# A change to a kernel

A Trainium2 kernel in raw Bass. Each change is traced through the code before it is run; then its result is given, and at the end why.

## The inputs

From the reference program:

~~~python
D_MODEL = 1024
BATCH = 1
SEQ = 512
DEPTH = 1
HEAD_DIM = 64
H_A = 8
H_B = 8
G_B = 2
R_B = H_B // G_B
H_TOT = H_A + H_B
D_A = H_A * HEAD_DIM
D_B = H_B * HEAD_DIM
D_MIX = D_A + D_B
D_KV_B = G_B * HEAD_DIM
DILATED = ((128, 1), (512, 4), (2048, 16))
CMP_LEN = 32
CMP_STRIDE = 16
CMP_HIDDEN = 256
SLC_BLOCK = 64
SLC_TOPK = 16
SLC_LOCAL = 2
WIN = 512
N_BUCKETS = 32
MAX_DIST = 2048
BLOCK_Q = 128
LN_EPS = 1e-5
NEG = -1e30
ALPHA = (2 * DEPTH) ** 0.25
BETA = (8 * DEPTH) ** -0.25
IN_SIZES = (D_A, D_A, D_A, D_A, D_B, 6 * D_KV_B, 3 * H_B, D_B)
IN_OFFSETS = tuple(int(v) for v in np.cumsum(IN_SIZES)[:-1])
D_IN = sum(IN_SIZES)
kernel_name = 'hymba_dilated_nsa_deepnorm_adaln'
_drawn_inputs = setup_inputs
def setup_inputs(seed: int = 0) -> dict:
    key = jax.random.key(seed)
    ks = jax.random.split(key, 12)
    f32 = jnp.float32
    col_scale = jnp.concatenate([
        jnp.ones(2 * D_A, f32), jnp.full((D_A,), BETA, f32), jnp.ones(D_A + D_B, f32),
        jnp.tile(jnp.repeat(jnp.array([1.0, BETA], f32), D_KV_B), 3),
        jnp.ones(3 * H_B + D_B, f32)])
    return {
        'x': jax.random.normal(ks[0], (BATCH, SEQ, D_MODEL), f32),
        'c': jax.random.normal(ks[1], (BATCH, D_MODEL), f32),
        'w_in': jax.random.normal(ks[2], (DEPTH, D_MODEL, D_IN), f32) * D_MODEL ** -0.5 * col_scale,
        'w_out': jax.random.normal(ks[3], (DEPTH, D_MIX, D_MODEL), f32) * D_MIX ** -0.5 * BETA,
        'cmp_pe': 0.02 * jax.random.normal(ks[4], (DEPTH, 2, CMP_LEN, HEAD_DIM), f32),
        'cmp_w1': jax.random.normal(ks[5], (DEPTH, 2, CMP_LEN * HEAD_DIM, CMP_HIDDEN), f32) * (CMP_LEN * HEAD_DIM) ** -0.5,
        'cmp_w2': jax.random.normal(ks[6], (DEPTH, 2, CMP_HIDDEN, HEAD_DIM), f32) * CMP_HIDDEN ** -0.5,
        'w_ada': jax.random.normal(ks[7], (DEPTH, D_MODEL, 3 * D_MODEL), f32) * 0.1 * D_MODEL ** -0.5,
        'b_ada': 0.01 * jax.random.normal(ks[8], (DEPTH, 3 * D_MODEL), f32),
        'ln_g': 1.0 + 0.01 * jax.random.normal(ks[9], (DEPTH, D_MODEL), f32),
        'ln_b': 0.01 * jax.random.normal(ks[10], (DEPTH, D_MODEL), f32),
        'rel_bias': 0.1 * jax.random.normal(ks[11], (N_BUCKETS, H_TOT), f32),
    }
def setup_inputs(seed=0):
    import zlib
    import numpy as np
    out = dict(_drawn_inputs(seed))
    spreads = {}
    factors = {'c': 2.878,
     'cmp_pe': 8.0,
     'cmp_w1': 4.375,
     'cmp_w2': 3.263,
     'w_ada': 2.789,
     'b_ada': 8.0,
     'ln_g': 5.688,
     'ln_b': 5.839,
     'rel_bias': 8.0}
    for name, (base, spread) in spreads.items():
        noise = np.random.default_rng([zlib.crc32(name.encode()), seed]).standard_normal(out[name].shape)
        drawn = base * np.exp(spread * noise) if base else spread * noise
        out[name] = __import__('jax').numpy.asarray(drawn.astype(out[name].dtype))
    for name, factor in factors.items():
        out[name] = (out[name] * factor).astype(out[name].dtype)
    return out
~~~

## The kernel

This version passes the check below. Parts that the changes do not touch are left out, as marked.

~~~python
from contextlib import ExitStack
import numpy as np
import concourse.bass as bass
from concourse import mybir
F32 = mybir.dt.float32
F32R = mybir.dt.float32r
ACT = mybir.ActivationFunctionType
ALU = mybir.AluOpType
AX = mybir.AxisListType
P = 128
SEQ = 512
D = 1024
NT = SEQ // P
KT = D // P
HD = 64
H_A = H_B = 8
N_B = 32
MAX_DIST = 2048
DILATED = ((128, 1), (512, 4), (2048, 16))
CMP_LEN, CMP_STRIDE, CMP_HID = 32, 16, 256
N_CMP = SEQ // CMP_STRIDE - 1
ALPHA = 2.0 ** 0.25
LN_EPS = 1e-5
BIG = 1e30
QA, KA, VA, ZA, QB, KVB, GB, ZB = 0, 512, 1024, 1536, 2048, 2560, 3328, 3352
W1ST = GB + 24 - KVB
PAIRS = 8
CW = 384
RAWC = 2 * W1ST
NRAW = 3
STORES = (2, 0, 1, 3)
DVE_LAST = (2, 1, 3)
POOL_COLS = (D, 448)
TROW = 640
CHUNKS = (
# ... lines 36 to 44 left out
TILES = [t for _, ts in CHUNKS for t in ts]
TILE = {t: n for n, t in enumerate(TILES)}
def units_of(c):
    if c < 4:
        return [("cmp", c, 0, 0, 0)] + [("att", c, h, br, i) for h in range(2) for br in range(2) for i in range(NT)]
    return [("att", c, h, 0, i) for h in range(2) for i in range(NT)]
LAG_T = 3
LAG_V = 5
N_PT = 3
UNITS = [u for c in range(PAIRS) for u in units_of(c)]
NU = len(UNITS)
UBASE = [sum(len(units_of(b)) for b in range(c)) for c in range(PAIRS + 1)]
GROUP = []
for _n, _u in enumerate(UNITS):
    GROUP.append(0 if _n == 0 else GROUP[-1] + (_u[0] == "cmp" or _u[4] == 0))
def evac_on_act(n):
    return UNITS[n][0] == "cmp" or UNITS[n][4] in (0, 3)
def group_last(m):
    return m + 1 == NU or GROUP[m + 1] != GROUP[m]
def evacs(n, on_act):
    return sum(evac_on_act(m) == on_act for m in range(n + 1))
def iters(s):
    return 6 if s == 0 else len(units_of(s - 1))
def quantum(s, j):
    return 3 * j / iters(s), 3 * (j + 1) / iters(s)
def ended(s, j, lag):
    j -= lag
    while j < 0:
        s -= 1
        if s < 0:
            return []
        j += iters(s)
    if s >= PAIRS:
        return []
    a, b = quantum(s, j)
    return [3 * s + e for e in range(3) if a <= e + 1 - 1e-3 < b]
WO = (4, 5, 6, 0, 1, 7, 2, 3)
N_EARLY = 5
SCALE_AT = {(7, 0): 0, (7, 2): 1, (7, 3): 2, (7, 5): 3, (7, 6): 4, (8, 1): 5, (8, 2): 6, (8, 4): 7}
OUT_PAIRS = (0, 1, 2, 4, 5, 3, 6, 7)
SPARE = {(4, 7): ("gate", 0), (4, 11): ("gate", 1), (5, 2): ("out", 0), (5, 6): ("out", 1), (6, 2): ("out", 2),
         (6, 7): ("out", 3), (7, 7): ("out", 4), (8, 3): ("out", 5), (8, 7): ("out", 6)}
AFTER = {(s, j + 1) if j + 1 < iters(s) else (s + 1, 0): v for (s, j), v in SPARE.items()}
def plan(s):
    n = iters(s)
    if s == 0:
        return [(1, ("ch", 1, 0)), (4, ("ch", 1, 1))]
    if s <= 6:
        p = [(n // 4, ("ch", s + 1, 0)), (3 * n // 4, ("ch", s + 1, 1))]
        if s <= 3:
            p += [(n // 4 + 2 + 3 * m, ("gate", 3 * (s - 1) + m, 0)) for m in range(3)]
        return sorted(p)
    if s == 7:
        return [(1 + 2 * q, ("wo", q, 0)) for q in range(3)]
    return [(0, ("wo", 3, 0)), (0, ("wo", 4, 0)), (2, ("wo", 5, 0)), (3, ("wo", 6, 0)), (5, ("wo", 7, 0))]
def at_iter(s, j):
    return [u for k, u in plan(s) if k == j]
RAW = [("p1", g, 0) for g in range(4)] + [("ch", 0, 0), ("ch", 0, 1)]
RAW += [("w1", 0, 0), ("w1", 0, 1), ("ch", 1, 0), ("w1", 0, 2), ("w1", 1, 0), ("ch", 1, 1), ("w1", 1, 1), ("w1", 1, 2)]
RAW += [u for s in range(1, PAIRS + 1) for _, u in plan(s)]
RAWI = {u: n for n, u in enumerate(RAW)}
RAWD = {"p1": 1, "ch": 3, "w1": 1, "gate": 1, "wo": 1}
W1PARTS = ((0, 6), (6, 12), (12, 16))
def raw_count(n):
    return sum(16 * RAWD[RAW[m][0]] for m in range(n % NRAW, n + 1, NRAW))
def split_no(u):
    return {"p1": u[1], "ch": 4 + 2 * u[1] + u[2], "wo": 20 + u[1]}[u[0]]
def build(nc, x, c_in, w_in, w_out, cmp_pe, cmp_w1, cmp_w2, w_ada, b_ada, ln_g, ln_b, rel_bias, consts, scratch, out):
    with ExitStack() as ctx:
        def sb(name, cols, dt=F32, parts=P):
            return ctx.enter_context(nc.sbuf_tensor(name, [parts, cols], dt))
        def sem(name):
            return ctx.enter_context(nc.semaphore(name))
        with nc.sbuf_tensor("x_tok", [P, 2 * KT * W1ST], F32) as x_tok_t:
            x_tok = [x_tok_t[:, (h + 1) * KT * W1ST - NT * 512:(h + 1) * KT * W1ST]
                     .rearrange("p (t d) -> p t d", t=NT) for h in range(2)]
        w_hi = sb("w_hi", KT * W1ST, F32R)
        w_lo = sb("w_lo", KT * W1ST, F32R)
        raw = sb("raw", NRAW * RAWC)
        with nc.sbuf_tensor("y_rows", [P, 2 * NT * D], F32) as y_rows:
# ... lines 125 to 127 left out
        with nc.sbuf_tensor("ada", [P, 2 * 4096], F32) as ada_t:
            ada = ada_t[:, :].rearrange("p (b s k f) -> p b s k f", b=2, s=2, k=KT)
        with nc.sbuf_tensor("z", [P, NT * D], F32) as z:
# ... lines 131 to 139 left out
        with nc.sbuf_tensor("os", [P, NT * D], F32) as os_:
# ... lines 141 to 144 left out
        tmp = sb("tmp", 512)
# ... lines 146 to 152 left out
        acc = sb("acc", 512)
        ident = sb("ident", P)
        flip = sb("flip", P)
        ones = sb("ones", P)
# ... lines 157 to 165 left out
        gates = small[:, 104:200]
# ... lines 167 to 176 left out
        hiv = h_hi[:, :].rearrange("p (k t) -> p k t", k=KT)
        lov = h_lo[:, :].rearrange("p (k t) -> p k t", k=KT)
        xT = os_[:, :].rearrange("p (k t) -> p k t", k=KT)
        bt = os_[:, 0:2 * 16 * 62].rearrange("p (v k n) -> p v k n", v=2, k=16)
        OS = os_[:, :].rearrange("p (t d) -> p t d", t=NT)
        Z = z[:, :].rearrange("p (t d) -> p t d", t=NT)
        K = kk[:, :].rearrange("p (s a l t) -> p s a l t", s=2, a=2, l=2)
        QS = qs[:, :].rearrange("p (s h t) -> p s h t", s=2, h=2)
        VB = vb[:, :].rearrange("p (t b g d) -> p t b g d", t=NT, b=2, g=2)
        VAv = [w[:, :].rearrange("p (s t h d) -> p s t h d", s=2, t=NT, h=2) for w in (va, vb)]
        T = tb_[:, :].rearrange("p (s h x) -> p s h x", s=2, h=2)
        Tc = tc[:, :].rearrange("p (s i h n) -> p s i h n", s=2, i=NT, h=2)
        KC = kc[:, :].rearrange("p (l g n) -> p l g n", l=2, g=2)
        W2 = w2[:, :].rearrange("p (v j d) -> p v j d", v=2, j=2)
        HS = hs[:, :].rearrange("p (j n) -> p j n", j=2)
        HSV = hsv[:, :].rearrange("p (j g r n) -> p j g r n", j=2, g=2, r=2)
        HE = he[:, :].rearrange("p (j n) -> p j n", j=2)
        G = gates.rearrange("p (t b h) -> p t b h", t=NT, b=3)
# ... lines 195 to 201 left out
        def out_tile(pair):
            return pair - 4 if pair >= 4 else pair + 4
        def rows(t):
            o = (2 + t % 2 + 4 * (t // 2)) * D
            return y_rows[:, o:o + D]
        def slot(n):
            return raw[:, (n % NRAW) * RAWC:(n % NRAW + 1) * RAWC]
        def split_at(w, u):
            kind, a, b = u
            if kind == "p1":
                return w[:, 2 * a * W1ST:2 * (a + 1) * W1ST]
            if kind == "ch":
                o = (a % 2) * KT * CW + b * 4 * CW
                return w[:, o:o + 4 * CW]
            return wo_at(w, a)
        def wo_at(w, k):
            if k < 6:
                return w[:, k * D:(k + 1) * D]
            hx = h_hi if w is w_hi else h_lo
            return hx[:, (k - 6) * D:(k - 5) * D]
        def width(u):
            return {"p1": RAWC, "ch": 4 * CW, "wo": D}[u[0]]
        def chunk(w, c, k, a, b):
            o = (c % 2) * KT * CW + k * CW
            return w[:, o + a:o + b]
        ps = ctx.enter_context(nc.psum_tensor("ps", [P, 4096], F32))
        def bank(b, a=0, n=512):
            return ps[:, 512 * b + a:512 * b + a + n]
        S_BANK, T_BANK, O_BANK = 2, 4, 6
        LATE_BANK = (2, 0, 4, 6)
        EARLY_EV = {2: (0, 1), **{j: (j - 1,) for j in range(3, 2 * NT)}}
        def x_bank(k):
            return (2, 3, 4, 5, 0, 1, 6, 7)[k]
        def spare_bank(s, j):
            n = UBASE[s - 1] + j - LAG_V
            return O_BANK + (GROUP[n] + 1) % 2
        out_bank_of = {v: spare_bank(*k) for k, v in SPARE.items()}
        def out_bank(i):
            return out_bank_of["out", i] if i < PAIRS - 1 else O_BANK + (GROUP[NU - 1] + 1) % 2
        def gate_bank(half):
            return out_bank_of["gate", half]
        small_in = sem("small_in")
# ... lines 244 to 254 left out
        pre_ev = sem("pre_ev")
# ... lines 256 to 261 left out
        ss_set = sem("ss_set")
        hhi_set = sem("hhi_set")
        hlo_set = sem("hlo_set")
        hi_set = sem("hi_set")
        lo_set = sem("lo_set")
        p1_used = sem("p1_used")
        tok_ev = sem("tok_ev")
        gb_exp = sem("gb_exp")
        gb_tr = sem("gb_tr")
        g_set = sem("g_set")
        kb_hi = sem("kb_hi")
        kb_lo = sem("kb_lo")
        bt_set = sem("bt_set")
        w1_used = sem("w1_used")
        he_set = sem("he_set")
# ... lines 277 to 318 left out
        def raw_free(eng, n):
            kind, a, b = RAW[n]
            if kind in ("p1", "ch", "wo"):
                eng.wait_ge(hi_set, split_no(RAW[n]) + 1)
                eng.wait_ge(lo_set, split_no(RAW[n]) + 1)
            elif kind == "w1":
                eng.wait_ge(w1_used, 3 * a + b + 1)
            else:
                eng.wait_ge(gate_used, a + 1)
        def raw_landed(eng, u):
            n = RAWI[u]
            eng.wait_ge(raw_in[n % NRAW], raw_count(n))
            return slot(n)
        def evacuated(eng, n):
            on_act = evac_on_act(n)
            eng.wait_ge(ev_act if on_act else ev_dve, evacs(n, on_act))
        def act_tiles(t):
            return sum(TILES[m][0] != "v" for m in range(t + 1))
        def store(sp, t):
            if t < len(POOL_COLS):
                sp.wait_ge(aff_set, t + 1)
            if t in DVE_LAST:
                sp.wait_ge(aff_dve, DVE_LAST.index(t) + 1)
            sp.dma_start(out[0, t * P:(t + 1) * P, :], rows(t)).then_inc(out_done, 16)
        block = ctx.enter_context(nc.Block())
        @block.sync
        def _(sp):
            sp.dma_start(cT, c_in.rearrange("o (p k) -> (o p) k", k=KT)).then_inc(cvec_in, 16)
            def load_ada(g):
                if g >= 2:
                    sp.wait_ge(ada_acc, g - 1)
                for half in range(2):
                    k4 = slice(4 * half, 4 * half + 4)
                    for s in range(2):
                        src = w_ada[:, s * D + 256 * g:s * D + 256 * (g + 1)].rearrange("(p k) f -> p k f", k=KT)
                        sp.dma_start(ada[:, g % 2, s, k4, :], src[:, k4, :]).then_inc(ada_in[g % 2][half], 16)
            def load_raw(n):
                if n >= NRAW:
                    raw_free(sp, n - NRAW)
                kind, a, b = RAW[n]
                d, s = slot(n), raw_in[n % NRAW]
                if kind == "p1":
                    sp.dma_start(d.rearrange("p (k f) -> p k f", k=2),
                                 w_in[2 * a * P:2 * (a + 1) * P, KVB:KVB + W1ST]
                                 .rearrange("(k p) f -> p k f", p=P)).then_inc(s, 16)
                elif kind == "ch":
                    dv = d[:, 0:4 * CW].rearrange("p (k f) -> p k f", k=4)
                    for m, col in enumerate(CHUNKS[a][0]):
                        sp.dma_start(dv[:, :, m * P:(m + 1) * P],
                                     w_in[4 * b * P:4 * (b + 1) * P, col:col + P]
                                     .rearrange("(k p) f -> p k f", p=P)).then_inc(s, 16)
# ... lines 370 to 373 left out
                elif kind == "gate" and a == KT:
                    sp.dma_start(d[0:1, 0:D], b_ada[:, 2 * D:3 * D]).then_inc(s, 16)
                elif kind == "gate":
                    sp.dma_start(d[:, 0:D], w_ada[:, 2 * D:3 * D].rearrange("(p k) f -> p k f", k=KT)[:, a, :])\
                        .then_inc(s, 16)
                else:
                    sp.dma_start(d[:, 0:D], w_out[WO[a] * P:(WO[a] + 1) * P, :]).then_inc(s, 16)
            def load_tables(c):
                if c >= 2:
                    sp.wait_ge(lg_set, UBASE[c - 1])
                h0 = H_A + 2 * c if c < 4 else 2 * (c - 4)
                src = bass.AP(scratch.tensor, h0 * TROW, [[1, P], [TROW, 2], [1, SEQ]])
                sp.dma_start(T[:, c % 2, :, :], src).then_inc(t_in[c % 2], 16)
            def load_x(half):
                sp.dma_start(x_tok[half], x[0, :, 512 * half:512 * half + 512].rearrange("(t p) d -> p t d", p=P))\
                    .then_inc(x_in[half], 16)
            load_x(0)
            load_ada(0)
            load_raw(0)
            load_x(1)
            for g in range(1, 4):
                load_raw(g)
                load_ada(g)
            sp.dma_start(W2, cmp_w2.rearrange("v (j p) d -> p v j d", p=P)).then_inc(w2_in, 16)
            sp.wait_ge(trow_ev, 1)
            sp.dma_start(scratch, trow).then_inc(trow_out, 16)
            sp.wait_ge(trow_out, 16)
            load_tables(0)
            load_tables(1)
            n = 4
            for s in range(PAIRS + 1):
# ... lines 405 to 407 left out
                while n <= last:
                    if n == RAWI["wo", 6, 0]:
                        sp.wait_ge(pj, 24)
                        for t in range(NT):
                            sp.dma_start(rows(t), x[0, t * P:(t + 1) * P, :]).then_inc(res_in[t], 16)
# ... lines 413 to 441 left out
            def split_lo(u):
                src = raw_landed(pool, u)
                n = width(u)
                pool.wait_ge(hi_set, split_no(u) + 1)
                nc.gpsimd.tensor_tensor(split_at(w_lo, u), src[:, 0:n], split_at(w_hi, u).bitcast(F32),
                                        ALU.subtract).then_inc(lo_set, 1)
            def compressed_bias(c):
                pool.wait_ge(t_in[c % 2], 16 * (c // 2 + 1))
                if c >= 2:
                    pool.wait_ge(lg_set, UBASE[c - 2] + 1)
                for i in range(NT):
                    n = 8 * i + 7
                    o = SEQ - P + CMP_LEN - 1 - P * i
                    ins = nc.gpsimd.tensor_copy(Tc[:, c % 2, i, :, 0:n],
                                                T[:, c % 2, :, o:o + CMP_STRIDE * (n - 1) + 1:CMP_STRIDE])
                ins.then_inc(tc_set, 1)
# ... lines 458 to 474 left out
            def gate_pair(c):
                col = D // 2 + P * c if c < 4 else P * (c - 4)
                pool.wait_ge(pj_dve, TILE["z", c % 4, 1] + 1)
                nc.gpsimd.tensor_tensor(OS[:, :, col:col + P], OS[:, :, col:col + P], Z[:, :, col:col + P],
                                        ALU.mult).then_inc(gated, 1)
# ... lines 480 to 511 left out
        def _(act):
            def split_hi(u):
                kind, a, b = u
                src = raw_landed(act, u)
                if kind == "wo":
                    act.wait_ge(wo_scaled, a + 1)
                if kind == "ch" and a == 0:
                    act.wait_ge(p1_used, 4)
                elif kind == "ch" and a == 1:
                    act.wait_ge(p1_used, KT)
                elif kind == "ch":
                    act.wait_ge(pj, 3 * (a - 1))
                elif kind == "wo":
                    act.wait_ge(pj, 21 if a < 3 else 24)
                n = width(u)
                nc.scalar.activation(split_at(w_hi, u), src[:, 0:n], ACT.Copy).then_inc(hi_set, 1)
            def q_or_k_hi(src, tile0, tile1, scale, s, n, backwards):
                for a, dst in ((0, tile0), (1, tile1)):
                    o = src[HD * a:HD * (a + 1), :]
                    if backwards:
                        o, dst = blocks(o)[:, :, ::-1], blocks(dst)
                    ins = nc.scalar.activation(dst, o, ACT.Copy, scale=scale)
                ins.then_inc(s, n)
# ... lines 535 to 552 left out
            def double_keys(t):
                kind, c, part = TILES[t]
                act.wait_ge(pj_dve, t + 1)
                act.dma_start(K[HD:P, c % 2, 0, :, :].bitcast(F32), K[0:HD, c % 2, 0, :, :].bitcast(F32))\
                    .then_inc(kdup[c % 2], 16)
                act.dma_start(K[0:HD, c % 2, 1, :, :].bitcast(F32), K[HD:P, c % 2, 1, :, :].bitcast(F32))\
                    .then_inc(kdup[c % 2], 16)
            def probs(n):
                kind, c, h, br, i = UNITS[n]
                act.wait_ge(lg_set, n + 1)
                if kind == "cmp":
                    v = lg[:, 512 * (n % 4):512 * (n % 4) + 256]
                    nc.scalar.activation(v, v, ACT.Exp, scale=-1.0).then_inc(ex_set, 1)
                else:
                    v = lg[:, 512 * (n % 4):512 * (n % 4) + P * (i + 1)]
                    nc.scalar.activation(v, v, ACT.Exp, bias=mn[:, n % 8:n % 8 + 1], scale=-1.0).then_inc(ex_set, 1)
            def evac(n):
                kind, c, h, br, i = UNITS[n]
                act.wait_ge(tr_done, n + 1)
                if n >= N_PT:
                    act.wait_ge(pv_done, n - N_PT + 1)
                w = 512 if kind == "cmp" else P * (i + 1)
                m = HD if kind == "cmp" else P
                nc.scalar.activation(pt[0:m, 512 * (n % N_PT):512 * (n % N_PT) + w], bank(T_BANK + n % 2)[0:m, 0:w],
                                     ACT.Copy).then_inc(ev_act, 1)
            def out_hi(i):
                k = out_tile(OUT_PAIRS[i])
                act.wait_ge(ot_tr, i + 1)
                nc.scalar.activation(OTh[:, :, P * k:P * (k + 1)], blocks(bank(out_bank(i))), ACT.Copy, scale=0.5)\
                    .then_inc(ot_hi, 1)
            def x_first(k):
                act.wait_ge(x_tr, k + 1)
                nc.scalar.activation(xT[:, k, :], bank(x_bank(k)), ACT.Copy).then_inc(xt_act, 1)
            act.dma_start(onehot, consts[:, 0:TROW]).then_inc(small_in, 16)
            act.dma_start(rel[N_B:N_B + 2, :], consts[N_B:N_B + 2, TROW:TROW + 16]).then_inc(small_in, 16)
# ... lines 588 to 590 left out
            for g in range(4):
# ... lines 592 to 594 left out
                if g == 0:
                    for k in range(4):
                        x_first(k)
                act.wait_ge(ss_set, g + 1)
                for k in (2 * g, 2 * g + 1):
                    act.wait_ge(xt_act if k < 4 else xt_dve, k % 4 + 1)
                    nc.scalar.activation(hiv[:, k, :], xT[:, k, :], ACT.Identity, bias=ss[:, k:k + 1],
                                         scale=ss[:, 8 + k:9 + k]).then_inc(hhi_set, 1)
            split_hi(("ch", 0, 0))
            split_hi(("ch", 0, 1))
            act.wait_ge(p1_used, KT)
            act.wait_ge(consts_set, 8)
            for b in range(2):
                nc.scalar.activation(VB[:, 2 * b:2 * b + 2, :, :, 0:HD].rearrange("p t b g d -> p t (b g) d"),
                                     bank(b).rearrange("p (t c d) -> p t c d", t=2, c=4), ACT.Copy)\
                    .then_inc(tok_ev, 1)
            for br in range(2):
                q_or_k_hi(bank(4 + br), K[0:HD, 0, br, 0, :], K[HD:P, 1, br, 0, :], 1.0, kb_hi, 1, False)
            nc.scalar.activation(tmp[96:120, :], bank(6)[96:120, :], ACT.Exp, scale=-1.0).then_inc(gb_exp, 1)
            act.wait_ge(kb_lo, 2)
            act.dma_start(K[HD:P, 0, :, :, :].bitcast(F32), K[0:HD, 0, :, :, :].bitcast(F32)).then_inc(kdup[0], 16)
            act.dma_start(K[0:HD, 1, :, :, :].bitcast(F32), K[HD:P, 1, :, :, :].bitcast(F32)).then_inc(kdup[1], 16)
            def hidden_exp(v):
                act.wait_ge(w1_used, 3 * (v + 1))
                if v:
                    act.wait_ge(hs_set, 1)
                o = 512 * (T_BANK, S_BANK)[v]
                nc.scalar.activation(HE, ps[:, o:o + 1024].rearrange("p (j n) -> p j n", j=2)[:, :, 0:62], ACT.Exp,
                                     scale=-1.0).then_inc(he_set, 1)
            n = 0
            for s in range(PAIRS + 1):
                for j in range(iters(s)):
# ... lines 627 to 643 left out
                    if s == 0 and j == 4:
# ... lines 645 to 647 left out
                        nc.scalar.activation(KC[0:HD, 0, :, 0:N_CMP], src, ACT.Copy)
                        nc.scalar.activation(KC[HD:P, 0, :, 0:N_CMP], src, ACT.Copy).then_inc(kc_hi, 1)
                    if s == 0 and j == 5:
                        hidden_exp(1)
# ... lines 652 to 658 left out
            for t in range(NT):
# ... lines 660 to 666 left out
                if 1 <= t <= len(POOL_COLS):
                    act.wait_ge(nmr_set, t)
                    nc.scalar.activation(rows(t - 1), rows(t - 1), ACT.Identity, bias=nmr[:, t - 1:t],
                                         scale=rstd[:, t - 1:t]).then_inc(norm_set, 1)
        @block.vector
        def _(dve):
            steps = [0]
            def link(ins):
                steps[0] += 1
                ins.then_inc(dve_step, 1)
                dve.wait_ge(dve_step, steps[0])
# ... lines 678 to 696 left out
                    else:
                        ins.then_inc(ada_acc, 1)
            def shift_scale(g):
                dve.wait_ge(ada_red, g + 1)
                dve.wait_ge(pre_ev, 1)
                sv = ss.rearrange("p (s k) -> p s k", s=2)[:, :, 2 * g:2 * g + 2]
                nc.vector.tensor_tensor(sv, bank(7, 64 + 4 * g, 4).rearrange("p (s k) -> p s k", s=2),
                                        ba.rearrange("p (s k) -> p s k", s=2)[:, :, 2 * g:2 * g + 2],
                                        ALU.add).then_inc(ss_set, 1)
            def h_low(k):
                dve.wait_ge(hhi_set, k + 1)
                link(nc.vector.tensor_scalar(xT[:, k, :], xT[:, k, :], ss[:, 8 + k:9 + k], ss[:, k:k + 1],
                                             ALU.mult, ALU.add))
                nc.vector.tensor_tensor(lov[:, k, :], xT[:, k, :], hiv[:, k, :].bitcast(F32),
                                        ALU.subtract).then_inc(hlo_set, 1)
            def x_second(k):
                dve.wait_ge(x_tr, k + 1)
                nc.vector.tensor_copy(xT[:, k, :], bank(x_bank(k))).then_inc(xt_dve, 1)
            ada_sums(0)
            dve.wait_ge(pre_tr, 1)
            nc.vector.tensor_copy(trow, ps[0:16, 0:TROW]).then_inc(trow_ev, 1)
            dve.wait_ge(pre_tr, 2)
            nc.vector.tensor_copy(ba[:, 0:8], bank(6, 0, 8))
            nc.vector.tensor_scalar(ba[:, 8:16], bank(6, 8, 8), 1.0, None, ALU.add)
            nc.vector.tensor_copy(peT, bank(6, 16, 32)).then_inc(pre_ev, 1)
            for g in range(4):
                shift_scale(g)
                dve.wait_ge(ss_set, g + 1)
                h_low(2 * g)
                if g == 0:
# ... lines 727 to 734 left out
            def blocks_of(v):
                for par in range(2):
                    for g in range(2):
                        b = ps[HD * g:HD * (g + 1), 512 * (S_BANK + v):512 * (S_BANK + v) + 512]
                        src = bass.AP(b.tensor, b.offset + par, [list(b.ap[0]), [2, 16], [CMP_STRIDE, N_CMP]])
                        pe = peT[HD * par:HD * (par + 1), 16 * v:16 * v + 16].unsqueeze(2)\
                            .to_broadcast([HD, 16, N_CMP])
                        ins = nc.vector.tensor_tensor(bt[HD * par:HD * (par + 1), v, :, N_CMP * g:N_CMP * (g + 1)],
                                                      src, pe, ALU.add)
                ins.then_inc(bt_set, 1)
            def low(dst, src, hi, scale, backwards):
                if backwards:
                    dst, src, hi = blocks(dst), blocks(src)[:, :, ::-1], blocks(hi)
                return nc.vector.scalar_tensor_tensor(out=dst, in0=src, scalar=scale, in1=hi.bitcast(F32),
                                                      op0=ALU.mult, op1=ALU.subtract)
            dve.wait_ge(p1_used, KT)
            blocks_of(0)
            for br in range(2):
                dve.wait_ge(kb_hi, br + 1)
                low(K[0:HD, 0, br, 1, :], bank(4 + br)[0:HD, :], K[0:HD, 0, br, 0, :], 1.0, False)
                low(K[HD:P, 1, br, 1, :], bank(4 + br)[HD:P, :], K[HD:P, 1, br, 0, :], 1.0, False).then_inc(kb_lo, 1)
            blocks_of(1)
            dve.wait_ge(gb_tr, 1)
            link(nc.vector.tensor_scalar(gates, bank(6, 0, 96), 1.0, None, ALU.add))
            link(nc.vector.reciprocal(gates, gates))
            dve.wait_ge(consts_set, 8)
            nc.vector.tensor_tensor(G0, G[:, :, 0, :], cmask.unsqueeze(2).to_broadcast([P, NT, 8]),
                                    ALU.mult).then_inc(g_set, 1)
            dve.wait_ge(g_set, 1)
            def hidden(v):
                dve.wait_ge(he_set, v + 1)
# ... lines 766 to 830 left out
            def cmp_norm(n):
                dve.wait_ge(ex_set, n + 1)
                v3 = lg[:, 512 * (n % 4):512 * (n % 4) + 256].rearrange("p (q n) -> p q n", n=32)
                link(nc.vector.tensor_reduce(rcc, v3, AX.X, ALU.add))
                link(nc.vector.reciprocal(rcc, rcc))
                nc.vector.tensor_tensor(v3, v3, rcc.unsqueeze(2).to_broadcast([P, 8, 32]),
                                        ALU.mult).then_inc(cn_set, 1)
            def evac(n):
                kind, c, h, br, i = UNITS[n]
                dve.wait_ge(tr_done, n + 1)
                if n >= N_PT:
                    dve.wait_ge(pv_done, n - N_PT + 1)
                w = P * (i + 1)
                nc.vector.tensor_copy(pt[:, 512 * (n % N_PT):512 * (n % N_PT) + w], bank(T_BANK + n % 2, 0, w))\
                    .then_inc(ev_dve, 1)
# ... lines 846 to 883 left out
            def gate_row(half):
                dve.wait_ge(grow, half + 1)
                nc.vector.tensor_scalar(gacc[:, 512 * half:512 * half + 512], bank(gate_bank(half)), 1.0, None,
                                        ALU.add).then_inc(g1_set, 1)
            def scale_wo(u):
                src = raw_landed(dve, u)[:, 0:D]
                dve.wait_ge(g1_set, 2)
                nc.vector.tensor_tensor(src, src, gacc[:, :], ALU.mult).then_inc(wo_scaled, 1)
            def out_lo(i):
                k = out_tile(OUT_PAIRS[i])
                dve.wait_ge(ot_hi, i + 1)
                nc.vector.scalar_tensor_tensor(out=OTl[:, :, P * k:P * (k + 1)], in0=blocks(bank(out_bank(i))),
                                               scalar=0.5, in1=OTh[:, :, P * k:P * (k + 1)].bitcast(F32), op0=ALU.mult,
                                               op1=ALU.subtract).then_inc(ot_lo, 1)
            def early(q):
                y = rows(q // 2)[:, 512 * (q % 2):512 * (q % 2) + 512]
                dve.wait_ge(res_in[q // 2], 16)
                dve.wait_ge(ya_done, q + 1)
                nc.vector.scalar_tensor_tensor(out=y, in0=y, scalar=ALPHA, in1=bank(q % 2), op0=ALU.mult,
                                               op1=ALU.add).then_inc(ya_ev, 1)
# ... lines 904 to 958 left out
            def late(t):
                dve.wait_ge(y_done, t + 1)
                b = 512 * LATE_BANK[t]
                link(nc.vector.tensor_tensor_reduce(out=rows(t), in0=ps[:, b:b + 1024], in1=rows(t), scale=1.0,
                                                    scalar=0.0, op0=ALU.add, op1=ALU.add, accum_out=ysum[:, t:t + 1]))
                nc.vector.tensor_scalar(nmean[:, t:t + 1], ysum[:, t:t + 1], -1.0 / D, None, ALU.mult)\
                    .then_inc(mean_set, 1)
                dve.wait_ge(mean_set, t + 1)
            def inverse(t):
                dve.wait_ge(sd_set, t + 1)
                nc.vector.reciprocal(rstd[:, t:t + 1], sdv[:, t:t + 1]).then_inc(rstd_set, 1)
            def centred(t):
                link(nc.vector.scalar_tensor_tensor(out=vrow, in0=rows(t), scalar=nmean[:, t:t + 1], in1=lng,
                                                    op0=ALU.add, op1=ALU.mult))
            def finish(t):
                nc.vector.scalar_tensor_tensor(out=rows(t), in0=vrow, scalar=rstd[:, t:t + 1], in1=lnb,
                                               op0=ALU.mult, op1=ALU.add).then_inc(aff_dve, 1)
            def factors(t):
                inverse(t)
                dve.wait_ge(rstd_set, t + 1)
                nc.vector.tensor_tensor(nmr[:, t:t + 1], nmean[:, t:t + 1], rstd[:, t:t + 1], ALU.mult)\
                    .then_inc(nmr_set, 1)
# ... lines 981 to 995 left out
            link(nc.vector.tensor_tensor(y, y, lng[:, POOL_COLS[1]:D], ALU.mult))
            nc.vector.tensor_tensor(y, y, lnb[:, POOL_COLS[1]:D], ALU.add).then_inc(aff_dve, 1)
            inverse(3)
            dve.wait_ge(rstd_set, 4)
            finish(3)
        @block.tensor
        def _(pe):
            mm = nc.tensor.matmul
            pe.wait_ge(small_in, 80)
            mm(ps[0:16, 0:512], rel, onehot[:, 0:512], start=True, stop=True)
            mm(ps[0:16, 512:TROW], rel, onehot[:, 512:TROW], start=True, stop=True).then_inc(pre_tr, 1)
            pe.wait_ge(consts_set, 1)
            nc.tensor.transpose(bank(6, 0, 16), ba_row, ident[0:16, 0:16])
            nc.tensor.transpose(bank(6, 16, 32), pe_row, ident[0:32, 0:32]).then_inc(pre_tr, 1)
            def three(dst, ah, al, bh, bl, start, stop, shared=False):
                mm(dst, ah, bh, start=start, stop=False, skip_group_check=shared)
                mm(dst, ah, bl, start=False, stop=False, skip_group_check=shared)
                return mm(dst, al, bh, start=False, stop=stop, skip_group_check=shared)
            def col(w, k, a, b):
                return w[:, k * W1ST + a:k * W1ST + b]
            def v_cols(w, k):
                a = w[:, k * W1ST + 3 * P:k * W1ST + 4 * P]
                return bass.AP(a.tensor, a.offset, [list(a.ap[0]), [2 * P, 2], [1, P]])
            def ada_total(g):
                pe.wait_ge(ada_acc, g + 1)
                if g >= 1:
                    pe.wait_ge(ss_set, g)
                for q in range(4):
                    s, e = q // 2, q % 2
                    ins = mm(bank(7, 64 + 4 * g + q, 1), acc[:, 256 * s + P * e:256 * s + P * (e + 1)],
                             ones[:, 0:1], start=True, stop=True)
                ins.then_inc(ada_red, 1)
            for k in range(KT):
                if k % 4 == 0:
                    pe.wait_ge(x_in[k // 4], 16)
                if k == 4:
                    ada_total(0)
                    pe.wait_ge(trow_ev, 1)
                    pe.wait_ge(pre_ev, 1)
                if k == KT - 1:
                    pe.wait_ge(ss_set, 1)
                for t in range(NT):
                    ins = nc.tensor.transpose(bank(x_bank(k), P * t, P),
# ... lines 1039 to 1041 left out
            for g in range(4):
                pe.wait_ge(hi_set, g + 1)
                pe.wait_ge(lo_set, g + 1)
                for k in (2 * g, 2 * g + 1):
                    pe.wait_ge(hhi_set, k + 1)
                    pe.wait_ge(hlo_set, k + 1)
                    last = k == KT - 1
                    for b, a in ((2, 0), (3, 128), (4, 256), (5, 512)):
                        three(bank(b), col(w_hi, k, a, a + P), col(w_lo, k, a, a + P), hiv[:, k, :], lov[:, k, :],
                              k == 0, last)
                    if k == 0:
                        pe.wait_ge(xt_dve, 4)
                    if k % 2 and g < 3:
                        ada_total(g + 1)
                    for t in range(NT):
                        three(bank(t // 2, 256 * (t % 2), 256), hiv[:, k, P * t:P * (t + 1)],
                              lov[:, k, P * t:P * (t + 1)], v_cols(w_hi, k), v_cols(w_lo, k),
                              k == 0 and t % 2 == 0, last, True)
                    three(bank(6)[0:120, :], col(w_hi, k, W1ST - 120, W1ST), col(w_lo, k, W1ST - 120, W1ST),
                          hiv[:, k, :], lov[:, k, :], k == 0, last).then_inc(p1_used, 1)
            def gates_by_token():
                pe.wait_ge(gb_exp, 1)
                for t in range(NT):
                    ins = nc.tensor.transpose(bank(6, 24 * t, 24), tmp[96:120, P * t:P * (t + 1)],
                                              ident[96:120, 96:120])
                ins.then_inc(gb_tr, 1)
            def tile_range(t, lo, hi):
                c, e = t // 3, t % 3
                by_token = TILES[t][0] in "zv"
                part = TILES[t][2]
                groups = [(tt, k) for tt in range(2 * part, 2 * part + 2) for k in range(KT)] if by_token else \
                    [(0, k) for k in range(KT)]
                n = len(groups)
                for m, (tt, k) in enumerate(groups):
                    if not lo <= m / n < hi:
                        continue
                    if m == 0:
                        if t < 2:
                            pe.wait_ge(tok_ev, t + 1)
                        else:
                            pe.wait_ge(pj_dve, t - 1)
                    if e == 0 and k % 4 == 0:
                        pe.wait_ge(hi_set, 4 + 2 * c + k // 4 + 1)
                        pe.wait_ge(lo_set, 4 + 2 * c + k // 4 + 1)
                    if not by_token:
                        ins = three(bank(t % 2), chunk(w_hi, c, k, P * e, P * e + P),
                                    chunk(w_lo, c, k, P * e, P * e + P), hiv[:, k, :], lov[:, k, :],
                                    k == 0, k == KT - 1)
                    else:
                        ins = three(bank(t % 2, 256 * (tt % 2), 256), hiv[:, k, P * tt:P * (tt + 1)],
                                    lov[:, k, P * tt:P * (tt + 1)], chunk(w_hi, c, k, P, 3 * P),
                                    chunk(w_lo, c, k, P, 3 * P), k == 0, k == KT - 1)
                    if m == n - 1:
                        ins.then_inc(pj, 1)
            def project(s, j):
                a, b = quantum(s, j)
                for e in range(3):
                    lo, hi = a - e, b - e
                    if hi > 0 and lo < 1:
                        tile_range(3 * s + e, lo, hi)
            def compress1(v, part):
                src = raw_landed(pe, ("w1", v, part))
                if part == 0:
                    pe.wait_ge(bt_set, v + 1)
                    if v == 0:
                        pe.wait_ge(kb_lo, 2)
                k0, k1 = W1PARTS[part]
                for k in range(k0, k1):
                    for jj in range(2):
                        o = (k - k0) * CMP_HID + P * jj
                        ins = mm(bank((T_BANK, S_BANK)[v] + jj, 0, 62), src[:, o:o + P], bt[:, v, k, :], start=k == 0, stop=k == 15)
                ins.then_inc(w1_used, 1)
            def compress2(v):
                pe.wait_ge(hs_set, v + 1)
                if v == 0:
                    pe.wait_ge(w2_in, 16)
                    pe.wait_ge(ss_set, 4)
                    for jj in range(2):
                        ins = mm(bank(7)[0:HD, 0:62], W2[:, 0, jj, :], HS[:, jj, :], start=jj == 0, stop=jj == 1)
                else:
                    pe.wait_ge(g_set, 1)
                    for g in range(2):
                        for jj in range(2):
                            ins = mm(bank(6)[0:HD, HD * g:HD * (g + 1)],
                                     HSV[:, jj, g, :, :].rearrange("p r n -> p (r n)"), W2[:, 1, jj, :],
                                     start=jj == 0, stop=jj == 1)
                ins.then_inc(cmp2, 1)
# ... lines 1129 to 1171 left out
            def values(n):
                kind, c, h, br, i = UNITS[n]
                evacuated(pe, n)
                gi = GROUP[n]
                if n == 0 or GROUP[n - 1] != gi:
                    pe.wait_ge(cmp_set, 2)
                    pe.wait_ge(tok_ev, 2)
                    if c >= 4:
                        pe.wait_ge(pj_dve, TILE["v", c // 2 - 2, 1] + 1)
                    if gi >= 2:
                        pe.wait_ge(og_set, gi - 1)
                    if spared["gate"]:
                        pe.wait_ge(g1_set, spared["gate"])
                    if spared["out"]:
                        pe.wait_ge(ot_lo, spared["out"])
# ... lines 1187 to 1196 left out
                ins.then_inc(pv_done, 1)
            def gate_total(half):
                pe.wait_ge(gate_used, KT + 1)
                mm(bank(gate_bank(half)), ones[:, :], gacc[:, 512 * half:512 * half + 512], start=True, stop=True)\
                    .then_inc(grow, 1)
            def turn_out(i):
                k = out_tile(OUT_PAIRS[i])
                pe.wait_ge(gated, i + 1)
                for t in range(NT):
                    ins = nc.tensor.transpose(bank(out_bank(i), P * t, P), OS[:, t, P * k:P * (k + 1)], ident[:, :])
                ins.then_inc(ot_tr, 1)
            def out_product(b, t, half, q, start, stop):
                pe.wait_ge(hi_set, 21 + q)
                pe.wait_ge(lo_set, 21 + q)
                k = WO[q]
                pair = k + 4 if k < 4 else k - 4
                pe.wait_ge(ot_lo, OUT_PAIRS.index(pair) + 1)
                f = slice(512 * half, 512 * half + 512)
                return three(bank(b), OTh[:, t, P * k:P * (k + 1)], OTl[:, t, P * k:P * (k + 1)],
                             wo_at(w_hi, q)[:, f], wo_at(w_lo, q)[:, f], start, stop)
            def early_product(m, q0, q1):
                if q0 == 0:
                    if m < 2:
                        pe.wait_ge(pj_dve, 23 + m)
                    else:
                        pe.wait_ge(ya_ev, m - 1)
                for q in range(q0, q1):
                    ins = out_product(m % 2, m // 2, m % 2, q, q == 0, q == N_EARLY - 1)
                if q1 == N_EARLY:
                    ins.then_inc(ya_done, 1)
# ... lines 1227 to 1245 left out
            for s in range(PAIRS + 1):
                for j in range(iters(s)):
                    if s >= 1:
                        scores(n)
                    if s < PAIRS:
                        project(s, j)
                    if s == 0:
                        if j == 0:
                            gates_by_token()
                        for v, part in (((0, 0),), ((0, 1),), ((0, 2),), ((1, 0),), ((1, 1), (1, 2)), ())[j]:
                            compress1(v, part)
                        if j == 3:
                            compress2(0)
                        if j == 5:
                            compress2(1)
# ... lines 1261 to 1295 left out
            for q in range(N_EARLY, KT):
                late_product(NT - 1, q)
def blocks(ap):
    return ap.rearrange("p (i t) -> p i t", t=P)
def shape_constants():
# ... lines 1301 to 1315 left out
def kernel(**inputs):
# ... lines 1317 to 1320 left out
    for name in ("x", "c", "w_in", "w_out", "cmp_pe", "cmp_w1", "cmp_w2", "w_ada", "b_ada", "ln_g", "ln_b", "rel_bias"):
# ... lines 1322 to 1325 left out
        aps[name] = nc.dram_tensor("in_" + name, a.shape, F32, kind="ExternalInput").ap()
    arrays["in_consts"] = shape_constants()
    consts = nc.dram_tensor("in_consts", arrays["in_consts"].shape, F32, kind="ExternalInput").ap()
    scratch = nc.dram_tensor("bias_rows", (16, TROW), F32, kind="Internal").ap()
    out = nc.dram_tensor("out", (1, SEQ, D), F32, kind="ExternalOutput").ap()
# ... lines 1331 to 1335 left out
~~~

## The check

Each version is built for the chip and then run in the instruction-level simulator with its race detector on. The run must end, and the outputs must be finite and agree with the reference within bounds. A version can fail by a data race, a semaphore race, a deadlock, NaN or inf, wrong values, a read of memory that it has not written, or a refusal by the build. The simulator fills memory that was never written with NaN and refuses most reads of bytes that still belong to an earlier tile.

## Change 1, to the kernel above

~~~diff
--- before.py
+++ after.py
@@ -24,6 +24,8 @@
 BIG = 1e30
 QA, KA, VA, ZA, QB, KVB, GB, ZB = 0, 512, 1024, 1536, 2048, 2560, 3328, 3352
 W1ST = GB + 24 - KVB
+PIECES = ((0, 0, 3 * P), (4 * P, 3 * P, P), (3 * P, 4 * P, P), (5 * P, 5 * P, W1ST - 5 * P))
+TOK_BANK = (0, 1, 6, 7)
 PAIRS = 8
 CW = 384
 RAWC = 2 * W1ST
@@ -103,7 +105,7 @@
 RAW += [("w1", 0, 0), ("w1", 0, 1), ("ch", 1, 0), ("w1", 0, 2), ("w1", 1, 0), ("ch", 1, 1), ("w1", 1, 1), ("w1", 1, 2)]
 RAW += [u for s in range(1, PAIRS + 1) for _, u in plan(s)]
 RAWI = {u: n for n, u in enumerate(RAW)}
-RAWD = {"p1": 1, "ch": 3, "w1": 1, "gate": 1, "wo": 1}
+RAWD = {"p1": len(PIECES), "ch": 3, "w1": 1, "gate": 1, "wo": 1}
 W1PARTS = ((0, 6), (6, 12), (12, 16))
 def raw_count(n):
     return sum(16 * RAWD[RAW[m][0]] for m in range(n % NRAW, n + 1, NRAW))
@@ -267,7 +269,6 @@
         p1_used = sem("p1_used")
         tok_ev = sem("tok_ev")
         gb_exp = sem("gb_exp")
-        gb_tr = sem("gb_tr")
         g_set = sem("g_set")
         kb_hi = sem("kb_hi")
         kb_lo = sem("kb_lo")
@@ -358,9 +359,10 @@
                 kind, a, b = RAW[n]
                 d, s = slot(n), raw_in[n % NRAW]
                 if kind == "p1":
-                    sp.dma_start(d.rearrange("p (k f) -> p k f", k=2),
-                                 w_in[2 * a * P:2 * (a + 1) * P, KVB:KVB + W1ST]
-                                 .rearrange("(k p) f -> p k f", p=P)).then_inc(s, 16)
+                    for o, to, w in PIECES:
+                        sp.dma_start(d.rearrange("p (k f) -> p k f", k=2)[:, :, to:to + w],
+                                     w_in[2 * a * P:2 * (a + 1) * P, KVB + o:KVB + o + w]
+                                     .rearrange("(k p) f -> p k f", p=P)).then_inc(s, 16)
                 elif kind == "ch":
                     dv = d[:, 0:4 * CW].rearrange("p (k f) -> p k f", k=4)
                     for m, col in enumerate(CHUNKS[a][0]):
@@ -604,13 +606,17 @@
             split_hi(("ch", 0, 1))
             act.wait_ge(p1_used, KT)
             act.wait_ge(consts_set, 8)
-            for b in range(2):
-                nc.scalar.activation(VB[:, 2 * b:2 * b + 2, :, :, 0:HD].rearrange("p t b g d -> p t (b g) d"),
-                                     bank(b).rearrange("p (t c d) -> p t c d", t=2, c=4), ACT.Copy)\
-                    .then_inc(tok_ev, 1)
+            for half in range(2):
+                t, b = 2 * half, TOK_BANK[2 * half]
+                nc.scalar.activation(gates[:, 24 * t:24 * (t + 2)].rearrange("p (t f) -> p t f", t=2),
+                                     ps[:, 512 * b:512 * (b + 2)].rearrange("p (t f) -> p t f", t=2)[:, :, 256:280],
+                                     ACT.Exp, scale=-1.0).then_inc(gb_exp, 1)
+                for t in range(t, t + 2):
+                    nc.scalar.activation(VB[:, t, :, :, 0:HD].rearrange("p b g d -> p (b g) d"),
+                                         bank(TOK_BANK[t], 0, 256).rearrange("p (c d) -> p c d", c=4), ACT.Copy)\
+                        .then_inc(tok_ev, 1)
             for br in range(2):
                 q_or_k_hi(bank(4 + br), K[0:HD, 0, br, 0, :], K[HD:P, 1, br, 0, :], 1.0, kb_hi, 1, False)
-            nc.scalar.activation(tmp[96:120, :], bank(6)[96:120, :], ACT.Exp, scale=-1.0).then_inc(gb_exp, 1)
             act.wait_ge(kb_lo, 2)
             act.dma_start(K[HD:P, 0, :, :, :].bitcast(F32), K[0:HD, 0, :, :, :].bitcast(F32)).then_inc(kdup[0], 16)
             act.dma_start(K[0:HD, 1, :, :, :].bitcast(F32), K[HD:P, 1, :, :, :].bitcast(F32)).then_inc(kdup[1], 16)
@@ -700,7 +706,7 @@
                 dve.wait_ge(ada_red, g + 1)
                 dve.wait_ge(pre_ev, 1)
                 sv = ss.rearrange("p (s k) -> p s k", s=2)[:, :, 2 * g:2 * g + 2]
-                nc.vector.tensor_tensor(sv, bank(7, 64 + 4 * g, 4).rearrange("p (s k) -> p s k", s=2),
+                nc.vector.tensor_tensor(sv, bank(7, 320 + 4 * g, 4).rearrange("p (s k) -> p s k", s=2),
                                         ba.rearrange("p (s k) -> p s k", s=2)[:, :, 2 * g:2 * g + 2],
                                         ALU.add).then_inc(ss_set, 1)
             def h_low(k):
@@ -754,8 +760,8 @@
                 low(K[0:HD, 0, br, 1, :], bank(4 + br)[0:HD, :], K[0:HD, 0, br, 0, :], 1.0, False)
                 low(K[HD:P, 1, br, 1, :], bank(4 + br)[HD:P, :], K[HD:P, 1, br, 0, :], 1.0, False).then_inc(kb_lo, 1)
             blocks_of(1)
-            dve.wait_ge(gb_tr, 1)
-            link(nc.vector.tensor_scalar(gates, bank(6, 0, 96), 1.0, None, ALU.add))
+            dve.wait_ge(gb_exp, 2)
+            link(nc.vector.tensor_scalar(gates, gates, 1.0, None, ALU.add))
             link(nc.vector.reciprocal(gates, gates))
             dve.wait_ge(consts_set, 8)
             nc.vector.tensor_tensor(G0, G[:, :, 0, :], cmask.unsqueeze(2).to_broadcast([P, NT, 8]),
@@ -1013,17 +1019,14 @@
                 return mm(dst, al, bh, start=False, stop=stop, skip_group_check=shared)
             def col(w, k, a, b):
                 return w[:, k * W1ST + a:k * W1ST + b]
-            def v_cols(w, k):
-                a = w[:, k * W1ST + 3 * P:k * W1ST + 4 * P]
-                return bass.AP(a.tensor, a.offset, [list(a.ap[0]), [2 * P, 2], [1, P]])
             def ada_total(g):
                 pe.wait_ge(ada_acc, g + 1)
                 if g >= 1:
                     pe.wait_ge(ss_set, g)
                 for q in range(4):
                     s, e = q // 2, q % 2
-                    ins = mm(bank(7, 64 + 4 * g + q, 1), acc[:, 256 * s + P * e:256 * s + P * (e + 1)],
-                             ones[:, 0:1], start=True, stop=True)
+                    ins = mm(bank(7, 320 + 4 * g + q, 1), acc[:, 256 * s + P * e:256 * s + P * (e + 1)],
+                             ones[:, 0:1], start=g == 0, stop=True, skip_group_check=True)
                 ins.then_inc(ada_red, 1)
             for k in range(KT):
                 if k % 4 == 0:
@@ -1046,25 +1049,20 @@
                     pe.wait_ge(hhi_set, k + 1)
                     pe.wait_ge(hlo_set, k + 1)
                     last = k == KT - 1
-                    for b, a in ((2, 0), (3, 128), (4, 256), (5, 512)):
-                        three(bank(b), col(w_hi, k, a, a + P), col(w_lo, k, a, a + P), hiv[:, k, :], lov[:, k, :],
-                              k == 0, last)
+                    for b in range(4):
+                        three(bank(2 + b), col(w_hi, k, P * b, P * (b + 1)), col(w_lo, k, P * b, P * (b + 1)),
+                              hiv[:, k, :], lov[:, k, :], k == 0, last)
                     if k == 0:
                         pe.wait_ge(xt_dve, 4)
                     if k % 2 and g < 3:
                         ada_total(g + 1)
                     for t in range(NT):
-                        three(bank(t // 2, 256 * (t % 2), 256), hiv[:, k, P * t:P * (t + 1)],
-                              lov[:, k, P * t:P * (t + 1)], v_cols(w_hi, k), v_cols(w_lo, k),
-                              k == 0 and t % 2 == 0, last, True)
-                    three(bank(6)[0:120, :], col(w_hi, k, W1ST - 120, W1ST), col(w_lo, k, W1ST - 120, W1ST),
-                          hiv[:, k, :], lov[:, k, :], k == 0, last).then_inc(p1_used, 1)
-            def gates_by_token():
-                pe.wait_ge(gb_exp, 1)
-                for t in range(NT):
-                    ins = nc.tensor.transpose(bank(6, 24 * t, 24), tmp[96:120, P * t:P * (t + 1)],
-                                              ident[96:120, 96:120])
-                ins.then_inc(gb_tr, 1)
+                        if t == NT - 1:
+                            pe.wait_ge(ss_set, min((k + 1) // 2 + 1, 4))
+                        ins = three(bank(TOK_BANK[t], 0, 280), hiv[:, k, P * t:P * (t + 1)],
+                                    lov[:, k, P * t:P * (t + 1)], col(w_hi, k, 4 * P, W1ST), col(w_lo, k, 4 * P, W1ST),
+                                    k == 0, last, True)
+                    ins.then_inc(p1_used, 1)
             def tile_range(t, lo, hi):
                 c, e = t // 3, t % 3
                 by_token = TILES[t][0] in "zv"
@@ -1115,11 +1113,11 @@
                 pe.wait_ge(hs_set, v + 1)
                 if v == 0:
                     pe.wait_ge(w2_in, 16)
-                    pe.wait_ge(ss_set, 4)
+                    pe.wait_ge(tok_ev, 4)
                     for jj in range(2):
                         ins = mm(bank(7)[0:HD, 0:62], W2[:, 0, jj, :], HS[:, jj, :], start=jj == 0, stop=jj == 1)
                 else:
-                    pe.wait_ge(g_set, 1)
+                    pe.wait_ge(tok_ev, 3)
                     for g in range(2):
                         for jj in range(2):
                             ins = mm(bank(6)[0:HD, HD * g:HD * (g + 1)],
@@ -1175,7 +1173,7 @@
                 gi = GROUP[n]
                 if n == 0 or GROUP[n - 1] != gi:
                     pe.wait_ge(cmp_set, 2)
-                    pe.wait_ge(tok_ev, 2)
+                    pe.wait_ge(tok_ev, 4)
                     if c >= 4:
                         pe.wait_ge(pj_dve, TILE["v", c // 2 - 2, 1] + 1)
                     if gi >= 2:
@@ -1250,8 +1248,6 @@
                     if s < PAIRS:
                         project(s, j)
                     if s == 0:
-                        if j == 0:
-                            gates_by_token()
                         for v, part in (((0, 0),), ((0, 1),), ((0, 2),), ((1, 0),), ((1, 1), (1, 2)), ())[j]:
                             compress1(v, part)
                         if j == 3:
~~~

### Trace

1. Hunks in order.
   - Constants `PIECES`, `TOK_BANK = (0, 1, 6, 7)`.
   - `RAWD["p1"]` 1 → 4.
   - Semaphore `gb_tr` removed.
   - `load_raw`: one p1 DMA becomes four, on `raw_in`.
   - ACT: gates' Exp read from PSUM banks 0, 1, 6, 7 into `gates`; `VB` filled per token tile; `tok_ev` reaches 4, `gb_exp` 2; the old Exp into `tmp[96:120]` goes.
   - DVE `shift_scale`: bank 7 column 64 → 320.
   - DVE gates: wait `gb_exp` 2, in-place add.
   - PE: `v_cols` removed; `ada_total` columns 320.., `start=g == 0`, group check skipped.
   - PE p1 loop: four column blocks, four token products of 280 columns, new `ss_set` wait, `p1_used` on the last product; `gates_by_token` and its call removed.
   - PE `compress2`: waits become `tok_ev` 4 and 3; `values`: `tok_ev` 4.

2. Column map. `W1ST` = 3352 − 2560 = 792. The pieces send source 0..383 to 0..383, source 512..639 to 384..511, source 384..511 to 512..639, and source 640..791 to 640..791 (width 152). Their destinations tile 0..791 without gap or overlap. Old banks 2..5 took columns 0, 128, 256, 512; now `P * b` gives 0, 128, 256, 384, and staged 384 is source 512. Old `v_cols` took 384..511 and 640..767; now staged 512..767 holds those two, and 768..791 are the gates. `col(w_hi, k, 4 * P, W1ST)` is 280 wide, within the 512 columns of a bank. Values agree.

3. Do the raw counts hold? For p1, `raw_count(0)` = 64 and `raw_count(3)` = 128 on `raw_in[0]`; four DMAs of 16 each supply 64. `load_raw(3)` is issued only after `raw_free(sp, 0)` sees `hi_set` and `lo_set` at 1, which follow `raw_landed` at 64, so no increment of the second fill can meet the first wait. The waits are for the full sum, as the Trainium skill (DMA: Bandwidth & Descriptors) requires when several DMAs share a semaphore.

4. Bank 7 now holds ada sums at 320..335 and token tile 3 at 0..279. Do the written-bits break the ada sums? Sequence on PE: `ada_total(0)` with start at x-transpose k = 4, each q a finished single product in its own column; transpose k = 7 rewrites all 512 columns after `ss_set >= 1`; then p1 k = 0, t = 3 runs with `start=k == 0`. The Trainium skill (PSUM) says such a start clears the bits of the whole 2 KiB bank on the quadrants written; the output has 128 partitions, so all four. Columns 324..335 thus have clear bits. `ada_total(1)` comes at k = 1, after that start; with `start=False` it overwrites 324..327. `ada_total(2)` at k = 3 and `ada_total(3)` at k = 5 hit 328..331 and 332..335, untouched since the clear. Had they kept start=True they would have cleared tile 3's bits mid-sum; the new flag prevents it. PE products finish in program order, so this holds.

5. Does the old version's data show in column 320 at g = 0? `shift_scale(0)` reads it before `ss_set` 1, and transpose k = 7 waits for that. Nothing remains to be read there.

6. Bank collision on bank 7: DVE `shift_scale(g)` against PE token tile 3. Waits before t = 3: k = 0 → 1, k = 1 → 2, k = 2 → 2, k = 3 → 3, k = 4 → 3, k = 5 → 4, k = 6 → 4, k = 7 → 4. After `ada_total(1)` at k = 1, the products t = 0..2 go to banks 0, 1, 6, then PE waits for `ss_set` 2. The same pattern covers k = 3 and 5. `x_second(7)` reads bank 7 earlier; `pe.wait_ge(xt_dve, 4)` precedes the k = 0 token products and also covers banks 0, 1, 6.

7. Could those earlier waits form a cycle? At k = 1 PE needs `ss_set` 2; DVE's `shift_scale(1)` needs `ada_red` 2, already issued by PE, and before it `h_low(1)`, which needs `hhi_set` 2 from ACT, needing only `ss_set` 1 and `xt_act`. PE itself already waited for `hlo_set` 2. At k = 5 `ss_set` 4 needs `ada_red` 4, which `ada_total(3)` gave just before. The printed waits on `p1_used` sit at 4 and at `KT` after ACT's g loop, and at `KT` after DVE's; none stands before an `ss_set` increment. The insides of `ada_sums` are left out; its printed `ada_acc` increments are already required by the `ada_total` in front of each new wait. No cycle in the printed lines.

8. ACT reads after `p1_used >= 8`, which now rides the last product of k, bank 7, last of all on PE. Half 0: input `ps[:, 0:1024]` as [128, 2, 512], columns 256..279, shape [128, 2, 24]; output `gates[:, 0:48]` as [128, 2, 24]. Half 1: `b` = 6, `ps[:, 3072:4096]`, `gates[:, 48:96]`. `range(t, t + 2)` is evaluated before `t` is rebound, so it gives 0, 1 and 2, 3. The output is fp32 SBUF and the input fp32 PSUM, legal for ScalarE. Each bank's columns 0..279 were written. `VB[:, t]` merges b and g as the old form did.

9. Gate order: the old transposes put feature f of tile t at `24 * t + f`; the new Exp writes the same place, and `G` views it as (t b h). DVE waits `gb_exp` 2, then adds 1 in place through `link`, which waits for completion, then reciprocates. Whether another view of `small[:, 104:200]` is live then lies in left-out lines; the printed users are only the gates.

10. Release of banks 0, 1, 6, 7. `tok_ev` 1 follows both the half-0 gate read and the tile-0 read; the Trainium skill (PSUM) calls ScalarE's queue strict FIFO, and the increments sit on the readers themselves or on later ones. Is a gate read possibly still running at `tok_ev` 1? It shares no increment with `tok_ev`, so the question rests on in-order ACT completion; `KC[0:HD, ...]` followed by `KC[HD:P, ...].then_inc(kc_hi, 1)` leans on that too. The bank-0 reader behind it carries `tok_ev` 1, so with in-order completion the earlier one ends first. Projection tile 0 (bank 0) waits `tok_ev` 1 and tile 1 (bank 1) waits 2: bank 1's last read is t = 1. Sound.

11. `compress2(0)` writes bank 7 after `tok_ev` 4, the t = 3 read; `ss_set` 4 was already met at k = 5. `compress2(1)` writes bank 6 after `tok_ev` 3, the t = 2 read; DVE no longer reads bank 6 for gates, so dropping `g_set` leaves no reader. `values` at group start waits 4, covering all of `VB`.

12. The removed `gates_by_token` wait on `gb_exp` also ordered PE after ACT's `kb_hi` reads of banks 4 and 5. Is that order needed? `compress1(0, 0)` writes banks 4 and 5 after `kb_lo` 2, and `low` waits `kb_hi`; `compress1(1, 0)` writes banks 2 and 3 after `bt_set` 2. That closes it. `tmp[96:120]` loses both its printed writer and reader together.

13. Weighing: the riskiest new access is `ada_total` with `start=False` in bank 7 beside the open tile-3 sums. The k = 0 start clears its bits first, and `pe.wait_ge(ss_set, min((k + 1) // 2 + 1, 4))` keeps DVE off the bank. No fault was found in the printed lines; the remaining doubts are left-out users of `small`, and how the simulator judges a read beside an open group. The forecast is a pass.

Verdict before the run: it passes the check (chance of passing: 88 in 100).

### Result

The version passed the check.

## Why change 1 passed

A near version failed with a data race:

~~~text
PsumBankConflict: PSUM bank conflict (core 0): DVE READ(ps) and the earlier PE WRITE(ps) both use PSUM bank 7, partitions 0-31, and nothing orders them: the earlier instruction is PE instruction #92 and engine DVE is only synchronized with PE instructions through #80.
Prior Instruction I-2259 :  PE Matmult out=[dt.float32@ps_set+3584:[[4096, 128], [1, 280]]] in=[dt.float32r@w_hi_set+1304:[[6336, 128], [1, 280]], dt.float32r@h_lo_set+896:[[4096, 128], [1, 128]]] start_tensor_calc=False stop_tensor_calc=False tile_size=(128, 128) tile_position=(0, 0)  update:S[p1_used]++1
[cut]
~~~

From that version to this one:

~~~diff
--- before.py
+++ after.py
@@ -1055,8 +1055,9 @@
                     if k == 0:
                         pe.wait_ge(xt_dve, 4)
-                        pe.wait_ge(ss_set, 1)
                     if k % 2 and g < 3:
                         ada_total(g + 1)
                     for t in range(NT):
+                        if t == NT - 1:
+                            pe.wait_ge(ss_set, min((k + 1) // 2 + 1, 4))
                         ins = three(bank(TOK_BANK[t], 0, 280), hiv[:, k, P * t:P * (t + 1)],
                                     lov[:, k, P * t:P * (t + 1)], col(w_hi, k, 4 * P, W1ST), col(w_lo, k, 4 * P, W1ST),
~~~

The riskiest place is bank 7. The change puts token tile 3's running sums there (`TOK_BANK[3]` = 7, columns 0 to 279), beside the ada sums at 320 to 335. For g = 1 to 3, `shift_scale(g)` reads those on DVE while tile 3's sums are still open on PE.

The near version's message shows the break. I-2259 writes `ps_set+3584`, which is 7 × 512, the start of bank 7. Its operands `w_hi_set+1304` (792 + 512) and `h_lo_set+896` (512 + 384) make it the last product of k = 1, t = 3. DVE was synchronized with PE only through #80, and this write is #92. The four token tiles of k = 1 take 12 products, so #80 is the last product of `ada_total(1)`, and the DVE reader is `shift_scale(1)`, which waits for `ada_red` 2. Up to write #92, PE had waited for `ss_set` 1 at most, at k = 0 and in `ada_total(1)`.

The passing line `pe.wait_ge(ss_set, min((k + 1) // 2 + 1, 4))`, before t = 3, asks for 2 at k = 1, 3 at k = 3 and 4 at k = 5, so each read ends first.

The deciding rule is the Trainium skill's (PSUM): two engines must not use one bank and quadrant at once, disjoint columns included. The message reports that both use bank 7, partitions 0-31, and that nothing orders them. `start=g == 0` separately keeps the later ada products from clearing tile 3's written-bits.

The trace in hindsight. Step 6 decided it: its counts 1, 2, 2, 3, 3, 4, 4, 4 recount correctly, and it names the wait that the near version lacked. Step 4 closes the written-bits risk.

Step 7 rests partly on left-out lines: the call of `h_low(1)` and the inside of `ada_sums` are not printed. Step 10's claim that the gate read ends before the reader behind it rests on in-order ACT completion; the pass shows that the checker accepts it and settles nothing about the chip. The pass also settles, for the checker, the doubts in steps 9 and 13 about other users of `small` and a read beside an open group.

To carry over. When a change moves a running matmul sum into a PSUM bank that another engine still reads, check before each product into that bank for a wait on the latest reader, even where the columns are disjoint.
